# A change to a kernel

A Trainium2 kernel in Tile for eight cores. Each change is traced through the code before it is run; then its result is given, and at the end why.

## The inputs

From the reference program:

~~~python
D_MODEL = 1024
BATCH = 1
SEQ = 1024
DEPTH = 1
SSD_HEADS = 16
SSD_HEAD_DIM = 64
SSD_WIDTH = SSD_HEADS * SSD_HEAD_DIM
SSD_GROUPS = 2
SSD_STATE = 128
CONV_WIDTH = 4
CHUNK = 128
CONV_CH = SSD_WIDTH + 2 * SSD_GROUPS * SSD_STATE
ATT_HEADS = 16
ATT_HEAD_DIM = 64
ATT_WIDTH = ATT_HEADS * ATT_HEAD_DIM
Q_BLOCK = 128
MIX_WIDTH = SSD_WIDTH + ATT_WIDTH
IN_SIZES = (SSD_WIDTH, CONV_CH, SSD_HEADS, ATT_WIDTH, ATT_WIDTH, ATT_WIDTH, ATT_HEADS)
IN_WIDTH = sum(IN_SIZES)
D_FF = 4 * D_MODEL
EPS = 1e-5
kernel_name = "hymba_ssd_fox_sqrelu_block"
_first_inputs = setup_float32
_narrow_inputs = setup_float32
~~~

The reference program's inputs, by name, type and shape, before any split over the cores:

~~~text
x: bfloat16 [1, 1024, 1024]
norm_mix_w: bfloat16 [1, 1024]
w_in: bfloat16 [1, 1024, 5664]
conv_w: bfloat16 [1, 4, 1536]
conv_b: bfloat16 [1, 1536]
dt_bias: bfloat16 [1, 16]
a_log: bfloat16 [1, 16]
d_skip: bfloat16 [1, 16]
ssd_norm_w: bfloat16 [1, 1024]
f_bias: bfloat16 [1, 16]
w_out: bfloat16 [1, 2048, 1024]
norm_mlp_w: bfloat16 [1, 1024]
w_up: bfloat16 [1, 1024, 4096]
w_down: bfloat16 [1, 4096, 1024]
norm_final_w: bfloat16 [1024]
~~~

## The kernel

This version passes the check below. Parts that the changes do not touch are left out, as marked.

~~~python
import concourse.bass as bass
import concourse.tile as tile
from concourse import mybir
from concourse.kernels.custom_comms.operand import DstId, remote_transfer
from concourse.libnrt import PhysicalAddress, get_dma_mask_from_physical, logical_to_physical_core_id
from concourse.masks import make_identity
F32 = mybir.dt.float32
BF = mybir.dt.bfloat16
AF = mybir.ActivationFunctionType
OP = mybir.AluOpType
GROUPS = [list(range(8))]
EPS = 1e-5
NEG = -1.0e30
NEARLY = 3
def input_shard_spec():
    eight = ("core_a", "core_b", "hbm")
    return {
        "dt_bias": (None, eight),
        "a_log": (None, eight),
        "d_skip": (None, eight),
        "f_bias": (None, eight),
    }
def arms(tc):
    for arm in tc.SwitchCoreId([mybir.EngineType.Pool], n=128):
        me = arm.logical % 8
        base = arm.logical - me
        ps = logical_to_physical_core_id(arm.logical)
        pas, masks = [], []
        for r in range(8):
            pd = logical_to_physical_core_id(base + r)
            pas.append(PhysicalAddress.from_phys(pd))
            masks.append(get_dma_mask_from_physical(ps, pd))
        yield me, pas, masks
def spread(masks, ranks, per):
    taken, got = 0, {}
    for r in sorted(ranks, key=lambda r: bin(masks[r]).count("1")):
        free = [e for e in range(16) if masks[r] >> e & 1 and not taken >> e & 1][:per]
        assert len(free) == per
        got[r] = sum(1 << e for e in free)
        taken |= got[r]
    return got
def all_to_all(cc, sends):
    for me, pas, masks in arms(cc.tc):
        got = spread(masks, range(8), 2)
        for d, f, sem in sends:
            cc.remote_dma_fused(
                [
                    remote_transfer(
                        dst_ids=[DstId(rid=pas[r].rid, pnc=pas[r].pnc)],
                        dma_engine_mask=got[r], remote_sem=sem.sem, src=f(r), dst=d(me),
                    )
                    for r in range(8)
                ]
            )
def to_die(cc, sends):
    for me, pas, masks in arms(cc.tc):
        peers = range(me - me % 4, me - me % 4 + 4)
        got = spread(masks, peers, 4)
        for d, s, sem in sends:
            cc.remote_dma_fused(
                [
                    remote_transfer(
                        dst_ids=[DstId(rid=pas[r].rid, pnc=pas[r].pnc)],
                        dma_engine_mask=got[r], remote_sem=sem.sem, src=s, dst=d(me % 4),
                    )
                    for r in peers
                ]
            )
def exchange(tc, dst, f):
    with tc.collective(replica_groups=GROUPS, shared_outs=[dst], sems=1) as cc:
        all_to_all(cc, [(lambda me: dst[:, me], f, cc.sems[0])])
        cc.wait_inc(cc.sems[0], 16, acquire=[dst])
def gather_to_zero(tc, dsts, srcs):
    n = len(dsts)
    with tc.collective(replica_groups=GROUPS, shared_outs=dsts, sems=n) as cc:
        for me, pas, masks in arms(tc):
            for i in range(n):
                cc.remote_dma_fused(
                    [
                        remote_transfer(
                            dst_ids=[DstId(rid=pas[0].rid, pnc=pas[0].pnc)],
                            dma_engine_mask=masks[0], remote_sem=cc.sems[i].sem, src=srcs[i], dst=dsts[i][:, me],
                        )
                    ]
                )
            if me == 0:
                total = sum(bin(get_dma_mask_from_physical(pas[r].phys, pas[0].phys)).count("1") for r in range(8))
                for i in range(n):
                    cc.wait_inc(cc.sems[i], total, acquire=[dsts[i]])
SYNC = mybir.DependencyInfo(mybir.DependencyClass.Sync, mybir.DependencyReason.DATA)
ORDER = mybir.DependencyInfo(mybir.DependencyClass.NoSync, mybir.DependencyReason.DATA)
def kernel(tc, ins, outs):
# ... lines 93 to 100 left out
    def after(inst, *others):
        for o in others:
            tc.add_manual_dep(inst.ins, o.ins.name, SYNC, reason="after")
        return inst
    chain = []
    def load(out, in_, *others, depth=2):
        inst = nc.sync.dma_start(out=out, in_=in_)
        if chain:
            tc.add_manual_dep(inst.ins, chain[-1].ins.name, ORDER, reason="order")
        if len(chain) >= depth:
            after(inst, chain[-depth])
        after(inst, *others)
        chain.append(inst)
        return inst
    es = ExitStack()
    const = es.enter_context(tc.sbuf_pool(name="const", bufs=1))
    wpool = es.enter_context(tc.sbuf_pool(name="wbig", bufs=1))
    psum = es.enter_context(tc.psum_pool(name="psum", bufs=4))
    def bank(tag="a"):
        return psum.tile([128, 512], F32, tag=tag, name="bk")
    def bankh(tag="a"):
        return psum.tile([128, 1024], BF, tag=tag, name="bkh")
    es3 = ExitStack()
    p3 = es3.enter_context(tc.sbuf_pool(name="p3", bufs=1))
    es1 = ExitStack()
    p1 = es1.enter_context(tc.sbuf_pool(name="p1", bufs=1, side="right"))
    xb = p1.tile([128, 2, 1024], BF, name="xb", tag="xb")
    xh = p1.tile([6, 1024], BF, name="xh")
# ... lines 129 to 132 left out
    rows = const.tile([24, 128], BF, name="rows")
# ... lines 134 to 137 left out
    taps = const.tile([5, 384], BF, name="taps")
    w_in = ins["w_in"][0].rearrange("(k p) n -> p k n", p=128)
    w_bc = p1.tile([128, 8, 2, 128], BF, name="w_bc")
# ... lines 141 to 149 left out
    w_v = p1.tile([128, 8, 132], BF, name="w_v")
# ... lines 151 to 154 left out
    w = {n: p1.tile([128, 8, 128], BF, name="w_" + n) for n in offs}
    ident = const.tile([128, 128], BF, name="ident")
    identf = const.tile([128, 128], F32, name="identf")
    make_identity(nc, ident[:])
    make_identity(nc, identf[:])
    maskT = const.tile([128, 128], BF, name="maskT")
    maskN = const.tile([128, 128], BF, name="maskN")
    tri = const.tile([128, 128], F32, name="tri")
    onesf = const.tile([128, 128], F32, name="onesf")
    ones1 = const.tile([128, 1], BF, name="ones1")
    nhalf = const.tile([128, 8], F32, name="nhalf")
# ... lines 166 to 170 left out
    nc.gpsimd.affine_select(out=maskT[:], in_=maskT[:], compare_op=OP.is_ge, fill=NEG, base=0, pattern=[[1, 128]], channel_multiplier=-1)
    nc.gpsimd.affine_select(out=maskN[:], in_=maskN[:], compare_op=OP.is_ge, fill=NEG, base=0, pattern=[[-1, 128]], channel_multiplier=1)
    nc.gpsimd.affine_select(out=tri[:], in_=onesf[:], compare_op=OP.is_ge, fill=0.0, base=0, pattern=[[1, 128]], channel_multiplier=-1)
    steps = const.tile([6, 8], F32, name="steps")
# ... lines 175 to 177 left out
    inner = const.tile([6, 1], F32, name="inner")
    pid_v = nc.vector.partition_id()
    nc.vector.tensor_copy(out=inner[:], in_=steps[:, ds(pid_v, 1)])
    ssq = const.tile([128, 4], F32, name="ssq")
    rst = const.tile([128, 4], F32, name="rst")
    xn = p1.tile([128, 2, 1024], BF, name="xn", tag="xn")
    jh = p1.tile([128, 1027], BF, name="jh", tag="ux")
    nc.vector.memset(ssq[:], 1.0)
    nc.vector.tensor_tensor_reduce(
        out=xn[:, 0, :], in0=xb[:, 0, :], in1=xb[:, 0, :], scale=1.0, scalar=0.0, op0=OP.mult, op1=OP.add,
        accum_out=ssq[:, 0:1],
    )
    nc.scalar.activation(out=xn[:, 1, :], in_=xb[:, 1, :], func=AF.Square, accum_out=ssq[:, 1:2])
    nc.vector.tensor_tensor_reduce(
        out=jh[0:6, 0:1024], in0=xh[:], in1=xh[:], scale=1.0, scalar=0.0, op0=OP.mult, op1=OP.add, accum_out=ssq[0:6, 2:3]
    )
    for i in range(3):
        np_ = 6 if i == 2 else 128
        c = slice(i, i + 1)
        nc.vector.tensor_scalar(
            out=ssq[0:np_, c], in0=ssq[0:np_, c], scalar1=1.0 / 1024, scalar2=EPS, op0=OP.mult, op1=OP.add
        )
        nc.gpsimd.tensor_tensor(out=rst[0:np_, c], in0=ssq[0:np_, c], in1=nhalf[0:np_, 0:1], op=OP.pow)
        if i < 2:
            nc.vector.tensor_scalar(
                out=xn[:, i, :], in0=xb[:, i, :], scalar1=rst[:, c], scalar2=None, op0=OP.mult
            )
        else:
            nc.vector.tensor_scalar(
                out=xh[:], in0=xh[:], scalar1=rst[0:6, c], scalar2=inner[:], op0=OP.mult, op1=OP.mult
            )
    hv = const.tile([128, 3, 2], BF, name="hv")
    dcol = const.tile([128, 1], BF, name="dcol")
    for i, n in enumerate(["dt_bias", "f_bias", "a_log"]):
        nc.scalar.dma_start(out=hv[:, i, :], in_=ins[n][0:1, :].to_broadcast([128, 2]))
    for h in range(2):
        nc.scalar.dma_start(
            out=dcol[64 * h : 64 * h + 64, :], in_=ins["d_skip"][0:1, h : h + 1].to_broadcast([64, 1])
        )
    cols = const.tile([128, 48], F32, name="cols")
    cps0 = bankh()
    nc.tensor.transpose(cps0[:, 0:24], rows[:], ident[0:24, 0:24])
    nc.vector.tensor_copy(out=cols[:, 0:24], in_=cps0[:, 0:24])
    def tap(b, j):
        return cols[:, 24 + 8 * b + j : 25 + 8 * b + j]
    xTo = p1.tile([128, 2, 8, 128], BF, name="xTo")
    xTh = p1.tile([128, 8, 2, 132], BF, name="xTh")
    for b in range(2):
        for half in range(2):
# ... lines 227 to 236 left out
        nc.scalar.copy(out=xTh[:, :, b, 3:131], in_=xTo[:, b])
# ... lines 238 to 247 left out
    for b in range(2):
        nc.vector.tensor_tensor(
            out=xTh[:, :, b, 0:3], in0=tph[:, 0:64].rearrange("p (k t) -> p k t", t=8)[:, :, 3 * b : 3 * b + 3],
            in1=cols[:, 0:8].unsqueeze(2).to_broadcast([128, 8, 3]), op=OP.mult,
        )
    diagD = const.tile([128, 128], BF, name="diagD")
    dcolf = const.tile([128, 1], F32, name="dcolf")
    nc.vector.tensor_copy(out=dcolf[:], in_=dcol[:])
    nc.vector.tensor_scalar(out=diagD[:], in0=ident[:], scalar1=dcolf[:], scalar2=None, op0=OP.mult)
    BCo = p1.tile([128, 2, 2, 128], BF, name="BCo")
    for i in range(2):
        ps = bank("b")
        for k in range(8):
            nc.tensor.matmul(
# ... lines 262 to 265 left out
        accb = p1.tile([128, 2, 128], F32, name="accb", bufs=2)
# ... lines 267 to 273 left out
        thb = p1.tile([128, 2, 128], F32, name="thb", bufs=1)
# ... lines 275 to 278 left out
    xTg = p1.tile([128, 8, 8, 128], BF, name="xTg")
    BCg = p3.tile([128, 4, 2, 2, 128], BF, name="BCg")
    with tc.collective(replica_groups=GROUPS, shared_outs=[xTg[:], BCg[:]], sems=3, alternate_barrier_sems=True) as cc:
        to_die(
            cc,
            [
                (lambda m: xTg[:, m], xTo[:, 0], cc.sems[0]),
                (lambda m: xTg[:, m + 4], xTo[:, 1], cc.sems[1]),
            ],
        )
        cc.wait_inc(cc.sems[0], 16, acquire=[xTg[:, 0:4]])
        cc.wait_inc(cc.sems[1], 16, acquire=[xTg[:, 4:8]])
        to_die(cc, [(lambda m: BCg[:, m], BCo[:], cc.sems[2])])
        cc.wait_inc(cc.sems[2], 16, acquire=[BCg[:]])
    def proj(n, half, tag):
        ps = bank(tag)
        for k in range(8):
            nc.tensor.matmul(
                ps[:].rearrange("p (s t) -> p s t", t=128), lhsT=w[n][:, k, :], rhs=xTg[:, 4 * half : 4 * half + 4, k, :],
                start=(k == 0), stop=(k == 7),
            )
        return ps
    Va = p3.tile([128, 8, 2, 128], BF, name="Va")
    nc.gpsimd.memset(Va[:], 1.0)
    raw = p3.tile([128, 8, 4], F32, name="raw")
# ... lines 304 to 320 left out
    w_ot = [wpool.tile([128, 4, 1024], BF, name=f"w_o{k}") for k in range(4)]
    w_upk = [wpool.tile([128, 4096], BF, name=f"w_up{k}") for k in range(4)]
# ... lines 323 to 328 left out
    x_own = const.tile([128, 1024], BF, name="x_own")
    load(x_own[:], ins["x"][0][ds(pid * 128, 128), :])
    wf = const.tile([128, 1024], BF, name="wf")
    load(wf[:], ins["norm_final_w"][:].unsqueeze(0).to_broadcast([128, 1024]))
    bias4 = const.tile([128, 4], F32, name="bias4")
    sgn4 = const.tile([128, 4], F32, name="sgn4")
    coef4 = const.tile([128, 4], F32, name="coef4")
    nc.vector.memset(sgn4[:, 0:2], 1.0)
    nc.vector.memset(sgn4[:, 2:4], -1.0)
    nc.vector.tensor_copy(out=bias4[:, 0:2], in_=hv[:, 0, :])
    nc.vector.tensor_scalar(out=bias4[:, 2:4], in0=hv[:, 1, :], scalar1=-1.0, scalar2=None, op0=OP.mult)
    nc.scalar.activation(out=coef4[:, 0:2], in_=hv[:, 2, :], func=AF.Exp)
    nc.vector.tensor_scalar(out=coef4[:, 0:2], in0=coef4[:, 0:2], scalar1=-1.0, scalar2=None, op0=OP.mult)
    nc.vector.memset(coef4[:, 2:4], -1.0)
    def b4(ap):
        return ap.unsqueeze(1).to_broadcast([128, 8, 4])
    sp = p3.tile([128, 8, 4], F32, name="sp")
    uu = p3.tile([128, 8, 4], F32, name="uu")
# ... lines 347 to 352 left out
    la = p3.tile([128, 8, 4], F32, name="la")
    nc.vector.tensor_tensor(out=la[:], in0=sp[:], in1=b4(coef4[:]), op=OP.mult)
    pre = p3.tile([128, 8, 2], F32, name="pre")
# ... lines 356 to 362 left out
    cum = p3.tile([128, 8, 4], F32, name="cum")
    tot = p3.tile([128, 8, 4], F32, name="tot")
    negc = p3.tile([128, 8, 2], F32, name="negc")
# ... lines 366 to 371 left out
    ncum = p3.tile([128, 8, 2], F32, name="ncum")
    nc.vector.tensor_scalar(out=ncum[:], in0=cum[:, :, 0:2], scalar1=-1.0, scalar2=None, op0=OP.mult)
    dec = p3.tile([128, 8, 2], F32, name="dec")
    nc.scalar.activation(out=dec[:], in_=tot[:, :, 0:2], func=AF.Exp)
    wst = p3.tile([128, 8, 2], F32, name="wst")
    nc.vector.tensor_tensor(out=wst[:], in0=tot[:, :, 0:2], in1=cum[:, :, 0:2], op=OP.subtract)
    nc.scalar.activation(out=wst[:], in_=wst[:], func=AF.Exp)
    Qh = [p3.tile([128, 1024], BF, name=f"Q{h}") for h in range(2)]
    Kh = [p3.tile([128, 1024], BF, name=f"K{h}") for h in range(2)]
    aux = [64, 0]
    for h in range(2):
        o = 64 - 64 * h
        nc.gpsimd.memset(Qh[h][o : o + 64, :], 0.0)
        nc.gpsimd.memset(Kh[h][o : o + 64, :], 0.0)
        nc.gpsimd.memset(Kh[h][aux[h] : aux[h] + 1, :], 1.0)
    for half in range(2):
        sl = slice(half * 512, half * 512 + 512)
        ps = proj("k", half, "b")
        for h in range(2):
            nc.scalar.copy(out=Kh[h][64 * h : 64 * h + 64, sl], in_=ps[64 * h : 64 * h + 64, :])
        ps = proj("q", half, "b")
        for h in range(2):
            nc.scalar.mul(out=Qh[h][64 * h : 64 * h + 64, sl], in_=ps[64 * h : 64 * h + 64, :], mul=0.125)
    xsT = p3.tile([128, 1024], BF, name="xsT")
    u_x = p1.tile([128, 1027], BF, name="u_x", tag="ux")
    nc.gpsimd.memset(u_x[:, 0:3], 0.0)
    for half in range(2):
        ps = proj("x", half, "b")
        nc.scalar.copy(out=u_x[:, 3 + half * 512 : 515 + half * 512], in_=ps[:])
    thx = p1.tile([128, 1024], F32, name="thx", tag="xb")
    uhx = p1.tile([128, 1024], F32, name="uhx", tag="xn")
    diagx = p1.tile([128, 4, 128], BF, name="diagx")
    for t in range(4):
        nc.gpsimd.tensor_scalar(out=diagx[:, t, :], in0=ident[:], scalar1=tap(2, t), scalar2=None, op0=OP.mult)
    for half in range(2):
# ... lines 407 to 412 left out
        th = thx[:, o : o + 512]
# ... lines 414 to 419 left out
    sz = p3.tile([128, 1024], BF, name="sz")
    for half in range(2):
        ps = proj("z", half, "b")
        th = p3.tile([128, 512], F32, name="th", tag="f5", bufs=4)
        nc.scalar.activation(out=th[:], in_=ps[:], func=AF.Tanh, scale=0.5)
        nc.vector.scalar_tensor_tensor(
            out=sz[:, half * 512 : half * 512 + 512], in0=th[:], scalar=1.0, in1=ps[:], op0=OP.add, op1=OP.mult
        )
    es1.close()
    p5a = es.enter_context(tc.sbuf_pool(name="p5a", bufs=1, side="right", reuse_waits="tile"))
    wd = ins["w_down"][0].rearrange("(k p) n -> p k n", p=128)
    w_upk += [p5a.tile([128, 4096], BF, name=f"w_up{k}") for k in range(4, 8)]
    for k in range(4, 8):
        load(w_upk[k][:], wu[:, k, :])
    w_dn = [p5a.tile([128, 4, 1024], BF, name=f"w_dn{i}") for i in range(NEARLY)]
    for i in range(NEARLY):
        load(w_dn[i][:], wd[:, 4 * i : 4 * i + 4, :])
    ncb = [p3.tile([128, 1024], F32, name=f"ncb{h}") for h in range(2)]
    ncbm = [p3.tile([128, 8, 128], F32, name=f"ncbm{h}") for h in range(2)]
    for h in range(2):
        for half in range(2):
            nps = bank()
            for c in range(4):
                nc.tensor.transpose(
                    nps[:, c * 128 : c * 128 + 128], negc[:, half * 4 + c, h : h + 1].to_broadcast([128, 128]), identf[:]
                )
            nc.scalar.copy(out=ncb[h][:, half * 512 : half * 512 + 512], in_=nps[:])
            nc.gpsimd.tensor_tensor(
                out=ncbm[h][:, half * 4 : half * 4 + 4, :],
                in0=ncb[h][:, half * 512 : half * 512 + 512].rearrange("p (a b) -> p a b", b=128),
                in1=maskN[:].unsqueeze(1).to_broadcast([128, 4, 128]), op=OP.add,
            )
    mx = [p3.tile([128, 8, 3], F32, name=f"mx{h}") for h in range(2)]
    negm = [p3.tile([128, 8], BF, name=f"negm{h}") for h in range(2)]
    for half in range(2):
        for i in range(half * 4, half * 4 + 4):
            n = (i + 1) * 128
            pieces = [(kc, min(512, n - kc)) for kc in range(0, n, 512)]
            banks = {}
            for kc, kw in pieces:
                for h in range(2):
                    hp = slice(64 * h, 64 * h + 64)
                    banks[h, kc] = bank()
                    nc.tensor.matmul(
                        banks[h, kc][:, 0:kw], lhsT=Qh[h][hp, i * 128 : i * 128 + 128], rhs=Kh[h][hp, kc : kc + kw],
                        start=True, stop=True,
                    )
            for h in range(2):
                todo = []
                for kc, kw in pieces:
                    if kc + kw == n:
                        kw -= 128
                        todo.insert(0, (banks[h, kc][:, kw : kw + 128], ncbm[h][:, i, :], 128))
                    if kw:
                        todo.append((banks[h, kc][:, 0:kw], ncb[h][:, kc : kc + kw], kw))
                for step, (a, b, kw) in enumerate(todo):
                    at = step if step < len(todo) - 1 else 2
                    jt = p3.tile([128, 512], BF, name="jt", tag="pt", bufs=4)
                    nc.vector.tensor_tensor_reduce(
                        out=jt[:, 0:kw], in0=a, in1=b, scale=1.0,
                        scalar=-3.0e38 if step == 0 else mx[h][:, i, step - 1 : step], op0=OP.add, op1=OP.max,
                        accum_out=mx[h][:, i, at : at + 1],
                    )
        for h in range(2):
            sel = slice(half * 4, half * 4 + 4)
            nc.vector.tensor_scalar(
                out=negm[h][:, sel], in0=mx[h][:, sel, 2], scalar1=-1.0, scalar2=None, op0=OP.mult
            )
            mps = bank()
            for c in range(4):
                nc.tensor.matmul(
                    mps[:, c * 128 : c * 128 + 128],
                    lhsT=negm[h][:, half * 4 + c : half * 4 + c + 1].to_broadcast([128, 128]),
                    rhs=ident[:], start=True, stop=True,
                )
            a = aux[h]
            nc.scalar.copy(out=Qh[h][a : a + 1, half * 512 : half * 512 + 512], in_=mps[a : a + 1, :])
    tpx = bankh("b")
    tpb = bankh("b")
    for c in range(8):
        s = slice(c * 128, c * 128 + 128)
        nc.tensor.transpose(tpx[:, s], xsT[:, s], ident[:])
        nc.tensor.transpose(tpb[:, s], BCg[:, c % 4, c // 4, 0, :], ident[:])
    xdt = p3.tile([128, 1024], BF, name="xdt", tag="xdt")
    xw = p3.tile([128, 1024], BF, name="xw", tag="xw")
    Bk = p3.tile([128, 1024], BF, name="Bk")
    def v16(ap):
        return ap.rearrange("p (a b) -> p a b", b=64)
    def b16(ap):
        return ap.rearrange("p a b -> p (a b)").unsqueeze(2).to_broadcast([128, 16, 64])
    dtc = p3.tile([128, 8, 2], F32, name="dtc")
# ... lines 511 to 513 left out
    nc.scalar.copy(out=Bk[:], in_=tpb[:])
    Mh = [p3.tile([128, 1024], BF, name=f"M{h}") for h in range(2)]
    E2 = p3.tile([128, 1024], F32, name="E2")
    cumx = p3.tile([128, 8, 128], F32, name="cumx")
# ... lines 518 to 520 left out
    for half in range(2):
        sl = slice(half * 512, half * 512 + 512)
# ... lines 523 to 528 left out
        for h in range(2):
# ... lines 530 to 534 left out
            for c in range(4):
                nc.tensor.matmul(
                    dps[:, c * 128 : c * 128 + 128],
                    lhsT=cum[:, half * 4 + c, h : h + 1].to_broadcast([128, 128]),
                    rhs=identf[:], is_transpose=True, start=False, stop=(c == 3), skip_group_check=True,
                )
            L = p3.tile([128, 512], F32, name="L", tag="f5", bufs=4)
            for c in range(4):
                nc.scalar.activation(
                    out=L[:, c * 128 : c * 128 + 128], in_=dps[:, c * 128 : c * 128 + 128], func=AF.Exp,
                    bias=ncum[:, half * 4 + c, h : h + 1],
                )
# ... lines 547 to 555 left out
    prev = p3.tile([128, 8, 128], BF, name="prev")
    nc.vector.memset(prev[:, 0, :], 0.0)
    Hs = None
    for half in range(2):
# ... lines 560 to 563 left out
        for c in range(4):
# ... lines 565 to 567 left out
            Hn = p3.tile([128, 128], F32, name="H", bufs=2)
# ... lines 569 to 579 left out
    yssd = p3.tile([128, 8, 128], BF, name="yssd")
    for half in range(2):
        sl = slice(half * 512, half * 512 + 512)
# ... lines 583 to 585 left out
        for c in range(4):
# ... lines 587 to 590 left out
            for h in range(2):
                nc.tensor.matmul(
                    yd[64 * h : 64 * h + 64, o], lhsT=xdt[:, cc * 128 + 64 * h : cc * 128 + 64 * h + 64], rhs=Mh[h][:, s],
                    start=False, stop=(c == 3), skip_group_check=True,
                )
        yt = p3.tile([128, 512], F32, name="yt", tag="f5", bufs=4)
        nc.vector.tensor_tensor(out=yt[:], in0=yo[:], in1=E2[:, sl], op=OP.mult)
        nc.vector.tensor_tensor(out=yt[:], in0=yd[:], in1=yt[:], op=OP.add)
        nc.vector.scalar_tensor_tensor(
            out=yssd[:, half * 4 : half * 4 + 4, :].rearrange("p a b -> p (a b)"), in0=yt[:], scalar=0.5, in1=sz[:, sl],
            op0=OP.mult, op1=OP.mult,
        )
    Yg = [wpool.tile([128, 8, 128], BF, name=f"Yg{i}") for i in range(2)]
    exchange(tc, Yg[0], lambda r: yssd[:, r])
    yatt = p3.tile([128, 8, 128], BF, name="yatt")
    onesr = const.tile([128, 1], F32, name="onesr")
    nc.vector.memset(onesr[:], 1.0)
    for half in range(2):
        nk = half * 4 + 4
        acc_o = [bank("b") for _ in range(2)]
        todo = []
        def pv():
            j, h, pt, q0, qw = todo.pop(0)
            nc.tensor.matmul(
                acc_o[h][:, q0 - half * 512 : 512], lhsT=Va[:, j, h, :], rhs=pt[:, 0:qw],
                start=(j == 0), stop=(j == nk - 1), skip_group_check=True,
            )
        for j in range(nk):
# ... lines 619 to 621 left out
            for h in range(2):
# ... lines 623 to 631 left out
                pt = p3.tile([128, 512], BF, name="pt", tag="pt", bufs=4)
                nc.scalar.activation(out=pt[:, 0:qw], in_=sps[:, 0:qw], func=AF.Exp, bias=negc[:, j, h : h + 1])
                todo.append((j, h, pt, q0, qw))
                if len(todo) > 2:
                    pv()
        while todo:
            pv()
        rb = [None, None]
        for h in range(2):
            so = 64 - 64 * h
            rsum = p3.tile([128, 512], F32, name="rsum", tag="f5", bufs=4)
            nc.scalar.copy(out=rsum[so : so + 1, :], in_=acc_o[h][so : so + 1, :])
            cps2 = bank()
            for c in range(4):
                nc.tensor.matmul(
                    cps2[:, c : c + 1], lhsT=rsum[so : so + 1, c * 128 : c * 128 + 128], rhs=onesr[so : so + 1, :],
                    start=True, stop=True,
                )
            rc = p3.tile([128, 4], F32, name="rc", bufs=2)
            rhi = p3.tile([128, 2, 4], BF, name="rhi", bufs=2)
            nc.vector.reciprocal(out=rc[:], in_=cps2[:, 0:4])
            nc.vector.tensor_copy(out=rhi[:, 0, :], in_=rc[:])
            nc.vector.tensor_tensor(out=rhi[:, 1, :], in0=rc[:], in1=rhi[:, 0, :], op=OP.subtract)
            rps = bank()
            for c in range(4):
                for part in range(2):
                    nc.tensor.matmul(
                        rps[:, c * 128 : c * 128 + 128], lhsT=rhi[:, part, c : c + 1].to_broadcast([128, 128]), rhs=ident[:],
                        start=(part == 0), stop=(part == 1),
                    )
            hp = slice(64 * h, 64 * h + 64)
            rec = p3.tile([128, 512], F32, name="rec", tag="f5", bufs=4)
            nc.scalar.copy(out=rec[hp, :], in_=rps[hp, :])
            nc.vector.tensor_tensor(
                out=yatt[hp, half * 4 : half * 4 + 4, :].rearrange("p a b -> p (a b)"), in0=acc_o[h][hp, :], in1=rec[hp, :],
                op=OP.mult,
            )
    exchange(tc, Yg[1], lambda r: yatt[:, r])
    sq = p3.tile([128, 8, 128], BF, name="sq", tag="xdt")
    nc.vector.tensor_tensor(out=sq[:], in0=Yg[0][:], in1=Yg[0][:], op=OP.mult)
    gps = bank("b")
    for g in range(2):
        for s in range(4):
            nc.tensor.matmul(gps[:, g : g + 1], lhsT=sq[:, g * 4 + s, :], rhs=ones1[:], start=(s == 0), stop=(s == 3))
    rgc = p3.tile([128, 2], F32, name="rgc")
# ... lines 677 to 681 left out
    rg = p3.tile([128, 2, 128], F32, name="rg")
    nc.scalar.copy(out=rg[:].rearrange("p a b -> p (a b)"), in_=gbc[:, 0:256])
    Ys = p3.tile([128, 8, 128], BF, name="Ys", tag="xw")
# ... lines 685 to 690 left out
    for d in range(8):
        o = hps[d // 4][:, (d % 4) * 128 : (d % 4) * 128 + 128]
        dc = slice(d * 128, d * 128 + 128)
        nc.tensor.matmul(o, lhsT=x_own[:, dc], rhs=ident[:], start=(d % 4 == 0), stop=False, skip_group_check=True)
        for s in range(8):
            nc.tensor.matmul(o, lhsT=w_ot[s // 4][:, s % 4, dc], rhs=Ys[:, s, :], start=False, stop=False, skip_group_check=True)
    es3.close()
    p5 = es.enter_context(tc.sbuf_pool(name="p5", bufs=1, reuse_waits="tile"))
    w_dn += [p5.tile([128, 4, 1024], BF, name=f"w_dn{i}") for i in range(NEARLY, 8)]
    hT = p5.tile([128, 8, 128], BF, name="hT")
    hb = p5.tile([128, 8, 128], BF, name="hb")
    hq = p5.tile([128, 8, 128], BF, name="hq")
    for n in range(2):
        for d in range(4 * n, 4 * n + 4):
            o = hps[n][:, (d % 4) * 128 : (d % 4) * 128 + 128]
            for s in range(8):
                att_mm = nc.tensor.matmul(
                    o, lhsT=w_ot[2 + s // 4][:, s % 4, d * 128 : d * 128 + 128], rhs=Yg[1][:, s, :], start=False, stop=(s == 7),
                    skip_group_check=True,
                )
        pv = hps[n][:].rearrange("p (a b) -> p a b", b=128)
        k4 = slice(4 * n, 4 * n + 4)
        nc.vector.tensor_tensor(
            out=hT[:, k4, :], in0=pv, in1=cols[:, 8 + 4 * n : 12 + 4 * n].unsqueeze(2).to_broadcast([128, 4, 128]),
            op=OP.mult,
        )
        nc.scalar.copy(out=hb[:, k4, :], in_=pv)
# ... lines 718 to 720 left out
    uT = p5.tile([128, 32, 128], BF, name="uT")
    def up_part(ups, fb, ks):
        for f in range(4):
            ff = fb * 4 + f
            for k in ks:
                nc.tensor.matmul(
                    ups[:, f * 128 : f * 128 + 128], lhsT=w_upk[k][:, ff * 128 : ff * 128 + 128], rhs=hT[:, k, :],
                    start=(k == 0 and f == 0), stop=(k == 7), skip_group_check=True,
                )
    def up_out(ups, fb):
        rl = p5.tile([128, 512], BF, name="rl", bufs=2)
        nc.scalar.activation(out=rl[:], in_=ups[:], func=AF.Relu)
        nc.vector.tensor_tensor(
            out=uT[:, fb * 4 : fb * 4 + 4, :].rearrange("p a b -> p (a b)"), in0=rl[:], in1=rl[:], op=OP.mult
        )
# ... lines 736 to 742 left out
    h1 = p5.tile([128, 1024], F32, name="h1")
    s2 = p5.tile([128, 4], F32, name="s2")
# ... lines 745 to 760 left out
    h2 = p5.tile([128, 1024], F32, name="h2")
    sf = p5.tile([128, 4], F32, name="sf")
    jk = p5.tile([128, 1024], BF, name="jk")
    for n in range(2):
        dp = bank()
        for f in range(32):
            nc.tensor.matmul(dp[:], lhsT=uT[:, f, :], rhs=w_dn[f // 4][:, f % 4, nsl[n]], start=(f == 0), stop=(f == 31))
        nc.vector.scalar_tensor_tensor(
            out=h2[:, nsl[n]], in0=dp[:], scalar=s2[:, 2:3], in1=h1[:, nsl[n]], op0=OP.mult, op1=OP.add
        )
        nc.scalar.activation(out=jk[:, nsl[n]], in_=h2[:, nsl[n]], func=AF.Square, accum_out=sf[:, n : n + 1])
# ... lines 772 to 774 left out
    every = [wpool.tile([128, 8, 256], BF, name=f"every{i}", tag=f"w_o{i}") for i in range(4)]
    obs = []
    for i in range(4):
        ob = p5.tile([128, 256], BF, name=f"ob{i}")
# ... lines 779 to 791 left out
~~~

## The check

Each version is built for the chip and then run in the instruction-level simulator with its race detector on. The run must end, and the outputs must be finite and agree with the reference within bounds. A version can fail by a data race, a semaphore race, a deadlock, NaN or inf, wrong values, a read of memory that it has not written, or a refusal by the build. The simulator fills memory that was never written with NaN and refuses most reads of bytes that still belong to an earlier tile. Tile gives a tile its slot at its first write; tiles of one tag take their slots in the order in which the code first writes them, while other ready work may be reordered; a deadlock over slots is found when the kernel is built.

## Change 1, to the kernel above

~~~diff
--- before.py
+++ after.py
@@ -69,7 +69,7 @@
 def exchange(tc, dst, f):
     with tc.collective(replica_groups=GROUPS, shared_outs=[dst], sems=1) as cc:
         all_to_all(cc, [(lambda me: dst[:, me], f, cc.sems[0])])
-        cc.wait_inc(cc.sems[0], 16, acquire=[dst])
+        cc.wait_inc(cc.sems[0], 16, acquire=[dst], expected_ns=2500)
 def gather_to_zero(tc, dsts, srcs):
     n = len(dsts)
     with tc.collective(replica_groups=GROUPS, shared_outs=dsts, sems=n) as cc:
@@ -115,11 +115,12 @@
     es = ExitStack()
     const = es.enter_context(tc.sbuf_pool(name="const", bufs=1))
     wpool = es.enter_context(tc.sbuf_pool(name="wbig", bufs=1))
-    psum = es.enter_context(tc.psum_pool(name="psum", bufs=4))
+    psum = es.enter_context(tc.psum_pool(name="psum", bufs=1))
+    nbufs = {"a": 3, "b": 3, "c": 2}
     def bank(tag="a"):
-        return psum.tile([128, 512], F32, tag=tag, name="bk")
+        return psum.tile([128, 512], F32, tag=tag, name="bk", bufs=nbufs[tag])
     def bankh(tag="a"):
-        return psum.tile([128, 1024], BF, tag=tag, name="bkh")
+        return psum.tile([128, 1024], BF, tag=tag, name="bkh", bufs=nbufs[tag])
     es3 = ExitStack()
     p3 = es3.enter_context(tc.sbuf_pool(name="p3", bufs=1))
     es1 = ExitStack()
@@ -188,9 +189,7 @@
         accum_out=ssq[:, 0:1],
     )
     nc.scalar.activation(out=xn[:, 1, :], in_=xb[:, 1, :], func=AF.Square, accum_out=ssq[:, 1:2])
-    nc.vector.tensor_tensor_reduce(
-        out=jh[0:6, 0:1024], in0=xh[:], in1=xh[:], scale=1.0, scalar=0.0, op0=OP.mult, op1=OP.add, accum_out=ssq[0:6, 2:3]
-    )
+    nc.scalar.activation(out=jh[0:6, 0:1024], in_=xh[:], func=AF.Square, accum_out=ssq[0:6, 2:3])
     for i in range(3):
         np_ = 6 if i == 2 else 128
         c = slice(i, i + 1)
@@ -199,21 +198,13 @@
         )
         nc.gpsimd.tensor_tensor(out=rst[0:np_, c], in0=ssq[0:np_, c], in1=nhalf[0:np_, 0:1], op=OP.pow)
         if i < 2:
-            nc.vector.tensor_scalar(
+            scaled = nc.vector.tensor_scalar(
                 out=xn[:, i, :], in0=xb[:, i, :], scalar1=rst[:, c], scalar2=None, op0=OP.mult
             )
         else:
             nc.vector.tensor_scalar(
                 out=xh[:], in0=xh[:], scalar1=rst[0:6, c], scalar2=inner[:], op0=OP.mult, op1=OP.mult
             )
-    hv = const.tile([128, 3, 2], BF, name="hv")
-    dcol = const.tile([128, 1], BF, name="dcol")
-    for i, n in enumerate(["dt_bias", "f_bias", "a_log"]):
-        nc.scalar.dma_start(out=hv[:, i, :], in_=ins[n][0:1, :].to_broadcast([128, 2]))
-    for h in range(2):
-        nc.scalar.dma_start(
-            out=dcol[64 * h : 64 * h + 64, :], in_=ins["d_skip"][0:1, h : h + 1].to_broadcast([64, 1])
-        )
     cols = const.tile([128, 48], F32, name="cols")
     cps0 = bankh()
     nc.tensor.transpose(cps0[:, 0:24], rows[:], ident[0:24, 0:24])
@@ -250,10 +241,6 @@
             out=xTh[:, :, b, 0:3], in0=tph[:, 0:64].rearrange("p (k t) -> p k t", t=8)[:, :, 3 * b : 3 * b + 3],
             in1=cols[:, 0:8].unsqueeze(2).to_broadcast([128, 8, 3]), op=OP.mult,
         )
-    diagD = const.tile([128, 128], BF, name="diagD")
-    dcolf = const.tile([128, 1], F32, name="dcolf")
-    nc.vector.tensor_copy(out=dcolf[:], in_=dcol[:])
-    nc.vector.tensor_scalar(out=diagD[:], in0=ident[:], scalar1=dcolf[:], scalar2=None, op0=OP.mult)
     BCo = p1.tile([128, 2, 2, 128], BF, name="BCo")
     for i in range(2):
         ps = bank("b")
@@ -286,10 +273,10 @@
                 (lambda m: xTg[:, m + 4], xTo[:, 1], cc.sems[1]),
             ],
         )
-        cc.wait_inc(cc.sems[0], 16, acquire=[xTg[:, 0:4]])
-        cc.wait_inc(cc.sems[1], 16, acquire=[xTg[:, 4:8]])
+        cc.wait_inc(cc.sems[0], 16, acquire=[xTg[:, 0:4]], expected_ns=3500)
+        cc.wait_inc(cc.sems[1], 16, acquire=[xTg[:, 4:8]], expected_ns=6000)
         to_die(cc, [(lambda m: BCg[:, m], BCo[:], cc.sems[2])])
-        cc.wait_inc(cc.sems[2], 16, acquire=[BCg[:]])
+        cc.wait_inc(cc.sems[2], 16, acquire=[BCg[:]], expected_ns=3000)
     def proj(n, half, tag):
         ps = bank(tag)
         for k in range(8):
@@ -330,6 +317,37 @@
     load(x_own[:], ins["x"][0][ds(pid * 128, 128), :])
     wf = const.tile([128, 1024], BF, name="wf")
     load(wf[:], ins["norm_final_w"][:].unsqueeze(0).to_broadcast([128, 1024]))
+    hv = const.tile([128, 3, 2], BF, name="hv")
+    dcol = const.tile([128, 1], BF, name="dcol")
+    for i, n in enumerate(["dt_bias", "f_bias", "a_log"]):
+        after(nc.scalar.dma_start(out=hv[:, i, :], in_=ins[n][0:1, :].to_broadcast([128, 2])), scaled)
+    for h in range(2):
+        after(
+            nc.scalar.dma_start(
+                out=dcol[64 * h : 64 * h + 64, :], in_=ins["d_skip"][0:1, h : h + 1].to_broadcast([64, 1])
+            ),
+            scaled,
+        )
+    diagD = const.tile([128, 128], BF, name="diagD")
+    dcolf = const.tile([128, 1], F32, name="dcolf")
+    nc.vector.tensor_copy(out=dcolf[:], in_=dcol[:])
+    nc.vector.tensor_scalar(out=diagD[:], in0=ident[:], scalar1=dcolf[:], scalar2=None, op0=OP.mult)
+    Qh = [p3.tile([128, 1024], BF, name=f"Q{h}") for h in range(2)]
+    Kh = [p3.tile([128, 1024], BF, name=f"K{h}") for h in range(2)]
+    aux = [64, 0]
+    for h in range(2):
+        o = 64 - 64 * h
+        nc.gpsimd.memset(Qh[h][o : o + 64, :], 0.0)
+        nc.gpsimd.memset(Kh[h][o : o + 64, :], 0.0)
+        nc.gpsimd.memset(Kh[h][aux[h] : aux[h] + 1, :], 1.0)
+    for half in range(2):
+        sl = slice(half * 512, half * 512 + 512)
+        ps = proj("k", half, "b")
+        for h in range(2):
+            nc.scalar.copy(out=Kh[h][64 * h : 64 * h + 64, sl], in_=ps[64 * h : 64 * h + 64, :])
+        ps = proj("q", half, "b")
+        for h in range(2):
+            nc.scalar.mul(out=Qh[h][64 * h : 64 * h + 64, sl], in_=ps[64 * h : 64 * h + 64, :], mul=0.125)
     bias4 = const.tile([128, 4], F32, name="bias4")
     sgn4 = const.tile([128, 4], F32, name="sgn4")
     coef4 = const.tile([128, 4], F32, name="coef4")
@@ -376,22 +394,70 @@
     wst = p3.tile([128, 8, 2], F32, name="wst")
     nc.vector.tensor_tensor(out=wst[:], in0=tot[:, :, 0:2], in1=cum[:, :, 0:2], op=OP.subtract)
     nc.scalar.activation(out=wst[:], in_=wst[:], func=AF.Exp)
-    Qh = [p3.tile([128, 1024], BF, name=f"Q{h}") for h in range(2)]
-    Kh = [p3.tile([128, 1024], BF, name=f"K{h}") for h in range(2)]
-    aux = [64, 0]
+    ncb = [p3.tile([128, 1024], F32, name=f"ncb{h}") for h in range(2)]
+    ncbm = [p3.tile([128, 8, 128], F32, name=f"ncbm{h}") for h in range(2)]
     for h in range(2):
-        o = 64 - 64 * h
-        nc.gpsimd.memset(Qh[h][o : o + 64, :], 0.0)
-        nc.gpsimd.memset(Kh[h][o : o + 64, :], 0.0)
-        nc.gpsimd.memset(Kh[h][aux[h] : aux[h] + 1, :], 1.0)
+        for half in range(2):
+            nps = bank()
+            for c in range(4):
+                nc.tensor.transpose(
+                    nps[:, c * 128 : c * 128 + 128], negc[:, half * 4 + c, h : h + 1].to_broadcast([128, 128]), identf[:]
+                )
+            nc.scalar.copy(out=ncb[h][:, half * 512 : half * 512 + 512], in_=nps[:])
+            nc.gpsimd.tensor_tensor(
+                out=ncbm[h][:, half * 4 : half * 4 + 4, :],
+                in0=ncb[h][:, half * 512 : half * 512 + 512].rearrange("p (a b) -> p a b", b=128),
+                in1=maskN[:].unsqueeze(1).to_broadcast([128, 4, 128]), op=OP.add,
+            )
+    mx = [p3.tile([128, 8, 3], F32, name=f"mx{h}") for h in range(2)]
+    negm = [p3.tile([128, 8], BF, name=f"negm{h}") for h in range(2)]
     for half in range(2):
-        sl = slice(half * 512, half * 512 + 512)
-        ps = proj("k", half, "b")
+        for i in range(half * 4, half * 4 + 4):
+            n = (i + 1) * 128
+            starts = range(0, n, 512)
+            step = [0, 0]
+            for kc in starts:
+                kw = min(512, n - kc)
+                bks = []
+                for h in range(2):
+                    hp = slice(64 * h, 64 * h + 64)
+                    bk = bank()
+                    nc.tensor.matmul(
+                        bk[:, 0:kw], lhsT=Qh[h][hp, i * 128 : i * 128 + 128], rhs=Kh[h][hp, kc : kc + kw],
+                        start=True, stop=True,
+                    )
+                    bks.append(bk)
+                for h in range(2):
+                    todo = []
+                    if kc + kw < n:
+                        todo.append((bks[h][:, 0:kw], ncb[h][:, kc : kc + kw], kw, False))
+                    else:
+                        if kw > 128:
+                            todo.append((bks[h][:, 0 : kw - 128], ncb[h][:, kc : kc + kw - 128], kw - 128, False))
+                        todo.append((bks[h][:, kw - 128 : kw], ncbm[h][:, i, :], 128, True))
+                    for a, b, cw_, last in todo:
+                        at = 2 if last else step[h]
+                        jt = p3.tile([128, 512], BF, name="jt", tag="pt", bufs=4)
+                        nc.vector.tensor_tensor_reduce(
+                            out=jt[:, 0:cw_], in0=a, in1=b, scale=1.0,
+                            scalar=-3.0e38 if step[h] == 0 else mx[h][:, i, step[h] - 1 : step[h]], op0=OP.add, op1=OP.max,
+                            accum_out=mx[h][:, i, at : at + 1],
+                        )
+                        step[h] += 1
         for h in range(2):
-            nc.scalar.copy(out=Kh[h][64 * h : 64 * h + 64, sl], in_=ps[64 * h : 64 * h + 64, :])
-        ps = proj("q", half, "b")
-        for h in range(2):
-            nc.scalar.mul(out=Qh[h][64 * h : 64 * h + 64, sl], in_=ps[64 * h : 64 * h + 64, :], mul=0.125)
+            sel = slice(half * 4, half * 4 + 4)
+            nc.vector.tensor_scalar(
+                out=negm[h][:, sel], in0=mx[h][:, sel, 2], scalar1=-1.0, scalar2=None, op0=OP.mult
+            )
+            mps = bank()
+            for c in range(4):
+                nc.tensor.matmul(
+                    mps[:, c * 128 : c * 128 + 128],
+                    lhsT=negm[h][:, half * 4 + c : half * 4 + c + 1].to_broadcast([128, 128]),
+                    rhs=ident[:], start=True, stop=True,
+                )
+            a = aux[h]
+            nc.scalar.copy(out=Qh[h][a : a + 1, half * 512 : half * 512 + 512], in_=mps[a : a + 1, :])
     xsT = p3.tile([128, 1024], BF, name="xsT")
     u_x = p1.tile([128, 1027], BF, name="u_x", tag="ux")
     nc.gpsimd.memset(u_x[:, 0:3], 0.0)
@@ -420,7 +486,7 @@
     sz = p3.tile([128, 1024], BF, name="sz")
     for half in range(2):
         ps = proj("z", half, "b")
-        th = p3.tile([128, 512], F32, name="th", tag="f5", bufs=4)
+        th = p3.tile([128, 512], F32, name="th", tag="f5", bufs=3)
         nc.scalar.activation(out=th[:], in_=ps[:], func=AF.Tanh, scale=0.5)
         nc.vector.scalar_tensor_tensor(
             out=sz[:, half * 512 : half * 512 + 512], in0=th[:], scalar=1.0, in1=ps[:], op0=OP.add, op1=OP.mult
@@ -434,66 +500,6 @@
     w_dn = [p5a.tile([128, 4, 1024], BF, name=f"w_dn{i}") for i in range(NEARLY)]
     for i in range(NEARLY):
         load(w_dn[i][:], wd[:, 4 * i : 4 * i + 4, :])
-    ncb = [p3.tile([128, 1024], F32, name=f"ncb{h}") for h in range(2)]
-    ncbm = [p3.tile([128, 8, 128], F32, name=f"ncbm{h}") for h in range(2)]
-    for h in range(2):
-        for half in range(2):
-            nps = bank()
-            for c in range(4):
-                nc.tensor.transpose(
-                    nps[:, c * 128 : c * 128 + 128], negc[:, half * 4 + c, h : h + 1].to_broadcast([128, 128]), identf[:]
-                )
-            nc.scalar.copy(out=ncb[h][:, half * 512 : half * 512 + 512], in_=nps[:])
-            nc.gpsimd.tensor_tensor(
-                out=ncbm[h][:, half * 4 : half * 4 + 4, :],
-                in0=ncb[h][:, half * 512 : half * 512 + 512].rearrange("p (a b) -> p a b", b=128),
-                in1=maskN[:].unsqueeze(1).to_broadcast([128, 4, 128]), op=OP.add,
-            )
-    mx = [p3.tile([128, 8, 3], F32, name=f"mx{h}") for h in range(2)]
-    negm = [p3.tile([128, 8], BF, name=f"negm{h}") for h in range(2)]
-    for half in range(2):
-        for i in range(half * 4, half * 4 + 4):
-            n = (i + 1) * 128
-            pieces = [(kc, min(512, n - kc)) for kc in range(0, n, 512)]
-            banks = {}
-            for kc, kw in pieces:
-                for h in range(2):
-                    hp = slice(64 * h, 64 * h + 64)
-                    banks[h, kc] = bank()
-                    nc.tensor.matmul(
-                        banks[h, kc][:, 0:kw], lhsT=Qh[h][hp, i * 128 : i * 128 + 128], rhs=Kh[h][hp, kc : kc + kw],
-                        start=True, stop=True,
-                    )
-            for h in range(2):
-                todo = []
-                for kc, kw in pieces:
-                    if kc + kw == n:
-                        kw -= 128
-                        todo.insert(0, (banks[h, kc][:, kw : kw + 128], ncbm[h][:, i, :], 128))
-                    if kw:
-                        todo.append((banks[h, kc][:, 0:kw], ncb[h][:, kc : kc + kw], kw))
-                for step, (a, b, kw) in enumerate(todo):
-                    at = step if step < len(todo) - 1 else 2
-                    jt = p3.tile([128, 512], BF, name="jt", tag="pt", bufs=4)
-                    nc.vector.tensor_tensor_reduce(
-                        out=jt[:, 0:kw], in0=a, in1=b, scale=1.0,
-                        scalar=-3.0e38 if step == 0 else mx[h][:, i, step - 1 : step], op0=OP.add, op1=OP.max,
-                        accum_out=mx[h][:, i, at : at + 1],
-                    )
-        for h in range(2):
-            sel = slice(half * 4, half * 4 + 4)
-            nc.vector.tensor_scalar(
-                out=negm[h][:, sel], in0=mx[h][:, sel, 2], scalar1=-1.0, scalar2=None, op0=OP.mult
-            )
-            mps = bank()
-            for c in range(4):
-                nc.tensor.matmul(
-                    mps[:, c * 128 : c * 128 + 128],
-                    lhsT=negm[h][:, half * 4 + c : half * 4 + c + 1].to_broadcast([128, 128]),
-                    rhs=ident[:], start=True, stop=True,
-                )
-            a = aux[h]
-            nc.scalar.copy(out=Qh[h][a : a + 1, half * 512 : half * 512 + 512], in_=mps[a : a + 1, :])
     tpx = bankh("b")
     tpb = bankh("b")
     for c in range(8):
@@ -538,7 +544,7 @@
                     lhsT=cum[:, half * 4 + c, h : h + 1].to_broadcast([128, 128]),
                     rhs=identf[:], is_transpose=True, start=False, stop=(c == 3), skip_group_check=True,
                 )
-            L = p3.tile([128, 512], F32, name="L", tag="f5", bufs=4)
+            L = p3.tile([128, 512], F32, name="L", tag="f5", bufs=3)
             for c in range(4):
                 nc.scalar.activation(
                     out=L[:, c * 128 : c * 128 + 128], in_=dps[:, c * 128 : c * 128 + 128], func=AF.Exp,
@@ -593,7 +599,7 @@
                     yd[64 * h : 64 * h + 64, o], lhsT=xdt[:, cc * 128 + 64 * h : cc * 128 + 64 * h + 64], rhs=Mh[h][:, s],
                     start=False, stop=(c == 3), skip_group_check=True,
                 )
-        yt = p3.tile([128, 512], F32, name="yt", tag="f5", bufs=4)
+        yt = p3.tile([128, 512], F32, name="yt", tag="f5", bufs=3)
         nc.vector.tensor_tensor(out=yt[:], in0=yo[:], in1=E2[:, sl], op=OP.mult)
         nc.vector.tensor_tensor(out=yt[:], in0=yd[:], in1=yt[:], op=OP.add)
         nc.vector.scalar_tensor_tensor(
@@ -602,12 +608,19 @@
         )
     Yg = [wpool.tile([128, 8, 128], BF, name=f"Yg{i}") for i in range(2)]
     exchange(tc, Yg[0], lambda r: yssd[:, r])
+    sel = p3.tile([16, 8, 128], BF, name="sel", tag="ncbm1")
+    nc.gpsimd.memset(sel[:], 1.0)
+    nc.gpsimd.affine_select(
+        out=sel[:], in_=sel[:], compare_op=OP.is_ge, fill=0.0, base=0, pattern=[[128, 8], [1, 128]], channel_multiplier=-64
+    )
+    nc.gpsimd.affine_select(
+        out=sel[:], in_=sel[:], compare_op=OP.is_ge, fill=0.0, base=63, pattern=[[-128, 8], [-1, 128]], channel_multiplier=64
+    )
     yatt = p3.tile([128, 8, 128], BF, name="yatt")
-    onesr = const.tile([128, 1], F32, name="onesr")
-    nc.vector.memset(onesr[:], 1.0)
+    rsum = p3.tile([128, 1024], F32, name="rsum", tag="ncbm0")
     for half in range(2):
         nk = half * 4 + 4
-        acc_o = [bank("b") for _ in range(2)]
+        acc_o = [bank("c") for _ in range(2)]
         todo = []
         def pv():
             j, h, pt, q0, qw = todo.pop(0)
@@ -636,37 +649,24 @@
                     pv()
         while todo:
             pv()
-        rb = [None, None]
         for h in range(2):
+            hp = slice(64 * h, 64 * h + 64)
             so = 64 - 64 * h
-            rsum = p3.tile([128, 512], F32, name="rsum", tag="f5", bufs=4)
-            nc.scalar.copy(out=rsum[so : so + 1, :], in_=acc_o[h][so : so + 1, :])
-            cps2 = bank()
-            for c in range(4):
-                nc.tensor.matmul(
-                    cps2[:, c : c + 1], lhsT=rsum[so : so + 1, c * 128 : c * 128 + 128], rhs=onesr[so : so + 1, :],
-                    start=True, stop=True,
-                )
-            rc = p3.tile([128, 4], F32, name="rc", bufs=2)
-            rhi = p3.tile([128, 2, 4], BF, name="rhi", bufs=2)
-            nc.vector.reciprocal(out=rc[:], in_=cps2[:, 0:4])
-            nc.vector.tensor_copy(out=rhi[:, 0, :], in_=rc[:])
-            nc.vector.tensor_tensor(out=rhi[:, 1, :], in0=rc[:], in1=rhi[:, 0, :], op=OP.subtract)
-            rps = bank()
-            for c in range(4):
-                for part in range(2):
-                    nc.tensor.matmul(
-                        rps[:, c * 128 : c * 128 + 128], lhsT=rhi[:, part, c : c + 1].to_broadcast([128, 128]), rhs=ident[:],
-                        start=(part == 0), stop=(part == 1),
-                    )
-            hp = slice(64 * h, 64 * h + 64)
-            rec = p3.tile([128, 512], F32, name="rec", tag="f5", bufs=4)
-            nc.scalar.copy(out=rec[hp, :], in_=rps[hp, :])
-            nc.vector.tensor_tensor(
-                out=yatt[hp, half * 4 : half * 4 + 4, :].rearrange("p a b -> p (a b)"), in0=acc_o[h][hp, :], in1=rec[hp, :],
-                op=OP.mult,
-            )
-    exchange(tc, Yg[1], lambda r: yatt[:, r])
+            nc.scalar.copy(
+                out=yatt[hp, half * 4 : half * 4 + 4, :].rearrange("p a b -> p (a b)"), in_=acc_o[h][hp, :]
+            )
+            nc.vector.tensor_copy(out=rsum[so : so + 1, half * 512 : half * 512 + 512], in_=acc_o[h][so : so + 1, :])
+    rs = wpool.tile([16, 128], F32, name="rs")
+    with tc.collective(replica_groups=GROUPS, shared_outs=[Yg[1][:], rs[:]], sems=1) as cc:
+        all_to_all(
+            cc,
+            [
+                (lambda me: rs[2 * me : 2 * me + 1, :], lambda r: rsum[64:65, 128 * r : 128 * r + 128], cc.sems[0]),
+                (lambda me: rs[2 * me + 1 : 2 * me + 2, :], lambda r: rsum[0:1, 128 * r : 128 * r + 128], cc.sems[0]),
+                (lambda me: Yg[1][:, me], lambda r: yatt[:, r], cc.sems[0]),
+            ],
+        )
+        cc.wait_inc(cc.sems[0], 48, acquire=[Yg[1][:], rs[:]], expected_ns=2500)
     sq = p3.tile([128, 8, 128], BF, name="sq", tag="xdt")
     nc.vector.tensor_tensor(out=sq[:], in0=Yg[0][:], in1=Yg[0][:], op=OP.mult)
     gps = bank("b")
@@ -694,6 +694,24 @@
         nc.tensor.matmul(o, lhsT=x_own[:, dc], rhs=ident[:], start=(d % 4 == 0), stop=False, skip_group_check=True)
         for s in range(8):
             nc.tensor.matmul(o, lhsT=w_ot[s // 4][:, s % 4, dc], rhs=Ys[:, s, :], start=False, stop=False, skip_group_check=True)
+    rcp = p3.tile([16, 128], F32, name="rcp")
+    rhl = p3.tile([16, 2, 128], BF, name="rhl")
+    nc.vector.reciprocal(out=rcp[:], in_=rs[:])
+    nc.vector.tensor_copy(out=rhl[:, 0, :], in_=rcp[:])
+    nc.vector.tensor_tensor(out=rhl[:, 1, :], in0=rcp[:], in1=rhl[:, 0, :], op=OP.subtract)
+    Ya = p3.tile([128, 8, 128], BF, name="Ya", tag="xdt")
+    for q in range(2):
+        rps = bank("c")
+        for s in range(4):
+            for part in range(2):
+                nc.tensor.matmul(
+                    rps[:, s * 128 : s * 128 + 128], lhsT=sel[:, 4 * q + s, :], rhs=rhl[:, part, :],
+                    start=(part == 0), stop=(part == 1),
+                )
+        nc.vector.tensor_tensor(
+            out=Ya[:, 4 * q : 4 * q + 4, :], in0=Yg[1][:, 4 * q : 4 * q + 4, :],
+            in1=rps[:].rearrange("p (a b) -> p a b", b=128), op=OP.mult,
+        )
     es3.close()
     p5 = es.enter_context(tc.sbuf_pool(name="p5", bufs=1, reuse_waits="tile"))
     w_dn += [p5.tile([128, 4, 1024], BF, name=f"w_dn{i}") for i in range(NEARLY, 8)]
@@ -705,7 +723,7 @@
             o = hps[n][:, (d % 4) * 128 : (d % 4) * 128 + 128]
             for s in range(8):
                 att_mm = nc.tensor.matmul(
-                    o, lhsT=w_ot[2 + s // 4][:, s % 4, d * 128 : d * 128 + 128], rhs=Yg[1][:, s, :], start=False, stop=(s == 7),
+                    o, lhsT=w_ot[2 + s // 4][:, s % 4, d * 128 : d * 128 + 128], rhs=Ya[:, s, :], start=False, stop=(s == 7),
                     skip_group_check=True,
                 )
         pv = hps[n][:].rearrange("p (a b) -> p a b", b=128)
@@ -762,7 +780,7 @@
     sf = p5.tile([128, 4], F32, name="sf")
     jk = p5.tile([128, 1024], BF, name="jk")
     for n in range(2):
-        dp = bank()
+        dp = bank("c")
         for f in range(32):
             nc.tensor.matmul(dp[:], lhsT=uT[:, f, :], rhs=w_dn[f // 4][:, f % 4, nsl[n]], start=(f == 0), stop=(f == 31))
         nc.vector.scalar_tensor_tensor(
~~~

### Trace

1. The diff, in order.
 - `exchange`: adds `expected_ns`; semaphore target unchanged.
 - PSUM pool: a 4, b 4 becomes a 3, b 3, c 2.
 - Norm: the `xh` square moves to ScalarE, into `jh` and `ssq[0:6, 2:3]`; `scaled` keeps an instruction.
 - `hv`, `dcol`, `diagD`, `dcolf`: moved later, their loads placed after `scaled`.
 - First collective: `expected_ns` only.
 - `Qh`/`Kh` and their projections move ahead of `bias4`; `ncb`, `ncbm`, `mx`, `negm` move ahead of `xsT`, with the max loop rewritten.
 - Tag `f5`: 4 to 3 buffers.
 - New `sel` (tag `ncbm1`), `rsum` (tag `ncbm0`), `rs` (wpool); attention accumulators go to tag c; the second exchange sends three items per peer on one semaphore.
 - New `rcp`, `rhl`, and `Ya` (p3, tag `xdt`); `att_mm` reads `Ya`; `dp` uses c.

2. PSUM. 3+3+2 = 8 banks of 2 KiB, which fills the memory exactly. `[128, 1024]` BF is also 2 KiB. Could an unseen tag miss `nbufs`? Four slots each for a and b already filled eight banks, so a third tag had no room before.

3. Norm. ScalarE takes `xh` on 6 partitions, with fp32 accumulation into the column the loop reads at i=2. At i=1 `scaled` is the last write of `xn`, so it is bound before the moved loads. `after` uses `.ins`, which `load` already uses on a DMA result. Legal.

4. Moved loads. Printed readers of `hv` are the `bias4` and `coef4` lines, after the new position; `dcolf` reads `dcol` after it too. Lines 304 to 320 are unseen.

5. Moved projections and maxima. `proj` reads `xTg`, acquired above, and `w`, in p1, which is still open. `negc` is declared before the new `ncb` loop; its writers sit in the unseen lines next to it. Max loop, i=0: n=128, one piece, `last`, seed -3.0e38, column 2. i=1: kw=256, columns 0:128 to column 0, then the diagonal seeded by column 0 into 2. i=4: n=640, 512 wide into 0, then 128 wide seeded by 0. i=7: n=1024, 512 into 0, 384 into 1, the diagonal seeded by 1 into 2. Each seed is written first. Two a-banks are live per piece against three slots, and the readers wait on nothing later. The score matmuls use only `hp` rows, so the later `aux` row is not mixed in.

6. Tag `f5`: `th`, `L` and `yt` are each consumed within their iteration; `rsum` and `rec` have left it. No printed chain holds more than three.

7. Space. f5 saves 2048 B per partition. `rs`, `rcp`, `rhl` add 512 B each, 1536 B. Do `sel` and `rsum` add more? `every` uses `tag=f"w_o{i}"` for tiles declared by name alone, so a name serves as tag; `rsum` is 4096 B in the 4096 B slot of `ncbm0`, `sel` is 2048 B in that of `ncbm1`. Total falls.

8. `sel`. The two selects keep 1 where 0 ≤ 128s+m-64p ≤ 63, so p = 2s + m//64. `rsum` row 64 is head 0 (so=64), sent to `rs[2*me]`; row 0 is head 1, sent to `rs[2*me+1]`. `Yg[1][:, s]` holds head m//64 of rank s. Indices agree. Both rows of `rsum` are filled over 0:512 and 512:1024 before the exchange.

9. Semaphore. `spread` gives 2 engines per peer, so each item brings 8×2 = 16 increments; three items bring 48, and `wait_inc(cc.sems[0], 48` waits for all of them. No partial threshold exists, so mixing items on one semaphore does no harm. How a 512-byte single-row transfer divides over two engines, the Trainium skill does not say for this fused remote form.

10. Accumulators. Half 1 needs the two c slots of half 0; the ScalarE and VectorE copies release them, and neither depends on half 1. `rps` follows the same way. Within `rps`, `start=(part == 0)` clears the bank's bits, but by then the preceding column group has both parts, and its data stays, as the Trainium skill's PSUM page states for clearing bits only. Operands are bf16 with K=16 from partition 0. The `Ya` multiply has one PSUM input. Legal.

11. `Ya`: who keeps its bytes until the last read? It is `p3.tile(..., tag="xdt")`, written just before `es3.close()`. The next line opens `p5` with `reuse_waits="tile"`, which takes over the space p3 gave up. Only then do the 64 attention matmuls read `rhs=Ya[:, s, :]`. The old operand `Yg[1]` lay in `wpool`, which stays open through `es`. So a p3 tile is now read after its pool is gone.

12. First trip: n=0, d=0, s=0 reads `Ya[:, 0, :]` after the close. After the 32 matmuls of n=0, `hT[:, 0:4, :]` and `hb[:, 0:4, :]` are written in p5; n=1 then reads `Ya` 32 more times. The five late `w_dn` tiles alone take 5×8192 = 40960 B of reused space. Whether one covers the xdt slot cannot be computed from the printed lines.

13. Does something close this? Releases depend on all accessors of a tile; if accessors after the close count, an overlapping p5 tile would wait for `att_mm`, and no cycle is seen. But no printed line keeps `Ya` alive: p3's other printed tiles, `Ys`, `rhl` and `sel` included, end their reads before the close. The suspicion stays open.

14. `dp` in c: two tiles, `rps` finished, two slots. The live banks in lines 736 to 742 are unseen.

15. Weighing. Indices, semaphore totals, maxima and PSUM groups hold on the printed lines. The fault that stands is the use of `Ya` after `es3.close()`, on every schedule past its pool's life. The likely form is a read of bytes no longer owned by `Ya`; a race or a builder refusal is the alternative, and a late-computed release could save it. The forecast is a failure through that read, held with moderate confidence.

Verdict before the run: it reads memory that it has not written, or goes out of bounds (chance of passing: 38 in 100).

### Result

The version passed the check.

## Why change 1 passed

A near version was refused by the build:

~~~text
ValueError: Not enough space for pool "p1" with 55.21875 kb per partition, max_allocated=0 in MemoryType.SB. There was 50.875 kb per partition left
Pool allocated at kernel.py:160
~~~

From that version to this one:

~~~diff
--- before.py
+++ after.py
@@ -609,5 +609,5 @@
     Yg = [wpool.tile([128, 8, 128], BF, name=f"Yg{i}") for i in range(2)]
     exchange(tc, Yg[0], lambda r: yssd[:, r])
-    sel = p3.tile([16, 8, 128], BF, name="sel")
+    sel = p3.tile([16, 8, 128], BF, name="sel", tag="ncbm1")
     nc.gpsimd.memset(sel[:], 1.0)
     nc.gpsimd.affine_select(
@@ -618,5 +618,5 @@
     )
     yatt = p3.tile([128, 8, 128], BF, name="yatt")
-    rsum = p3.tile([128, 1024], F32, name="rsum")
+    rsum = p3.tile([128, 1024], F32, name="rsum", tag="ncbm0")
     for half in range(2):
         nk = half * 4 + 4
~~~

The tightest printed place is SBUF space. `p3` is open beside `p1`, so each new `p3` slot leaves less for `p1`.

In the near version `sel` and `rsum` had no `tag=` and took slots of their own: 8×128×2 = 2048 B and 1024×4 = 4096 B per partition, 6 KiB together. The message reports 55.21875 kb wanted and 50.875 kb left, 4.34375 short. With `tag="ncbm1"` and `tag="ncbm0"` both go into slots of 8×128×4 = 4096 B that `ncbm` already has. Giving back 6 KiB would leave about 56.875, some 1.66 to spare (computed, no run prints it). The sharing rule, same tag and same slots, is from the code's language. On the printed lines the borrowing is safe, because the last printed reads of `ncbm[h][:, i, :]` are in the max loop, before `nc.gpsimd.memset(sel[:], 1.0)` and the `rsum` copies.

The place that looked most dangerous is `Ya`, a `p3` tile read by `rhs=Ya[:, s, :]` after `es3.close()`. A tile's release depends on all its accessors, so those matmuls count, and a new `p5` tile on `Ya`'s bytes likely waits for them. The pass agrees with this; the near version does not test it.

On a chip. No chip run of this version is shown, and a pass in the simulator leaves that open.

The trace in hindsight. Step 11 went wrong: "So a p3 tile is now read after its pool is gone." It took `es3.close()` as the end of the bytes. The close only ends the pool while the code is being traced; scheduling comes later, and a tile's release depends on all its accessors, including matmuls issued after the close. Step 13 named this rule and then left the doubt open because "no printed line keeps `Ya` alive". Step 15 then turned an open doubt into a fault "on every schedule", which no step had shown.

Step 7 reached the right conclusion on space: the slots are 4096 B and the tags match. It did not say that without those tags the same two tiles add 6144 B, so it missed that the tags decide the build.

The other recounts hold: 48 = 3×16 increments, 40960 = 5×8192 B, eight PSUM banks.

To carry over. When a tile is read after its pool is closed, check whether its release counts every accessor and whether the next pool waits for them before calling the bytes lost. When new tiles join a nearly full pool, add up what their tags save.
